# A change to a kernel

A Trainium2 kernel in Tile. Each change is traced through the code before it is run; then its result is given, and at the end why.

## The inputs

From the reference program:

~~~python
D_MODEL = 1024
BATCH = 1
SEQ = 512
DEPTH = 2
CHUNK = 64
Q_BLOCK = 128
N_MEM = 256
HEAD_DIM = 64
EPS = 1e-6
A_HEADS = D_MODEL // (2 * HEAD_DIM)
IDX_HEADS = 8
IDX_DIM = 64
TOPK_MAX = 256
B_VDIM = 2 * HEAD_DIM
B_HEADS = D_MODEL // (2 * B_VDIM)
C_HEADS = D_MODEL // HEAD_DIM
C_BAND = 9
REL_CLIP = 256
T5_BUCKETS = 32
T5_MAX_DIST = 128
T5_HEADS = A_HEADS + B_HEADS
M_HEADS = 4
M_DIM = 128
D_FF = 2816
kernel_name = 'hybrid_chunk_causal_encoder'
~~~

The reference program's inputs, by name, type and shape:

~~~text
x: float32 [1, 512, 1024]
mem: float32 [1, 256, 1024]
t5_bias: float32 [32, 12]
l0_ffn1_norm: float32 [1024]
l0_ffn1_wg: float32 [1024, 2816]
l0_ffn1_wu: float32 [1024, 2816]
l0_ffn1_wd: float32 [2816, 1024]
l0_mix_norm: float32 [1024]
l0_w_in: float32 [1024, 3656]
l0_a_q_norm: float32 [64]
l0_a_k_norm: float32 [64]
l0_idx_k_norm: float32 [64]
l0_b_q_norm: float32 [64]
l0_b_k_norm: float32 [64]
l0_b_lq1: float32 [64]
l0_b_lk1: float32 [64]
l0_b_lq2: float32 [64]
l0_b_lk2: float32 [64]
l0_b_subln: float32 [128]
l0_w_out: float32 [1024, 1024]
l0_mem_norm: float32 [1024]
l0_mem_src_norm: float32 [1024]
l0_mem_wq: float32 [1024, 512]
l0_mem_wkv: float32 [1024, 1024]
l0_mem_q_norm: float32 [128]
l0_mem_k_norm: float32 [128]
l0_mem_wo: float32 [512, 1024]
l0_ffn2_norm: float32 [1024]
l0_ffn2_wg: float32 [1024, 2816]
l0_ffn2_wu: float32 [1024, 2816]
l0_ffn2_wd: float32 [2816, 1024]
l1_ffn1_norm: float32 [1024]
l1_ffn1_wg: float32 [1024, 2816]
l1_ffn1_wu: float32 [1024, 2816]
l1_ffn1_wd: float32 [2816, 1024]
l1_mix_norm: float32 [1024]
l1_w_in: float32 [1024, 3072]
l1_c_q_norm: float32 [64]
l1_c_k_norm: float32 [64]
l1_c_rel_bias: float32 [513, 16]
l1_w_out: float32 [1024, 1024]
l1_mem_norm: float32 [1024]
l1_mem_src_norm: float32 [1024]
l1_mem_wq: float32 [1024, 512]
l1_mem_wkv: float32 [1024, 1024]
l1_mem_q_norm: float32 [128]
l1_mem_k_norm: float32 [128]
l1_mem_wo: float32 [512, 1024]
l1_ffn2_norm: float32 [1024]
l1_ffn2_wg: float32 [1024, 2816]
l1_ffn2_wu: float32 [1024, 2816]
l1_ffn2_wd: float32 [2816, 1024]
~~~

## The kernel

This version passes the check below. Parts that the changes do not touch are left out, as marked.

~~~python
import math
from contextlib import ExitStack
import numpy as np
import concourse.bass as bass
import concourse.tile as tile
from concourse import mybir
from concourse.masks import make_identity
F32 = mybir.dt.float32
F32R = mybir.dt.float32r
BF = mybir.dt.bfloat16
AF = mybir.ActivationFunctionType
OP = mybir.AluOpType
AX = mybir.AxisListType.X
PSUM = bass.MemoryType.PSUM
P = 128
S = 512
D = 1024
F = 2816
KB = D // P
FB = F // P
QB = S // P
NMEM = 256
EPS = 1e-6
BIG = 3.0e38
INADMISSIBLE = -3.0e38
TAKEN = -3.4e38
TAKEN_CUT = -3.2e38
MASK = -float(2.0 ** 99)
LAMBDA_INIT = 0.8 - 0.6 * math.exp(0.0)
L0_KINDS = [("iq", 0), ("bq", 0), ("bk", 0), ("bv", 0), ("aq", 0), ("ak", 0), ("av", 0)]
L1_KINDS = [("q", 0), ("k", 0), ("v", 0), ("q", 1), ("k", 1), ("v", 1)]
def step(gen, n=1):
    for _ in range(n):
        if gen is None or next(gen, "end") == "end":
            return False
    return True
def drain(gen):
    if gen is not None:
        for _ in gen:
            pass
class Encoder:
    def __init__(self, tc, ctx, I):
        self.tc, self.nc, self.I = tc, tc.nc, I
        nc = self.nc
        pool = lambda name, bufs, **kw: ctx.enter_context(tc.tile_pool(name=name, bufs=bufs, **kw))
        self.const = pool("const", 1)
        self.xp = pool("xp", 1)
        self.wp = pool("wp", 2)
# ... lines 49 to 51 left out
        self.ident = self.const.tile([P, P], F32, name="ident")
        make_identity(nc, self.ident)
        self.identb = self.const.tile([P, P], BF, name="identb")
        nc.vector.tensor_copy(self.identb, self.ident)
        self.ones = self.const.tile([P, 1], F32, name="ones")
        nc.vector.memset(self.ones, 1.0)
        self.mhalf = self.const.tile([P, 8], F32, name="mhalf")
        nc.vector.memset(self.mhalf, -0.5)
        cols = I["cols"].shape[1]
        self.cols = self.const.tile([P, cols], F32, name="cols")
        nc.sync.dma_start(self.cols, I["cols"])
        self.pflip = 0
        self.x = []
    def col(self, name):
        a, n = COLS[name]
        return self.cols[:, a:a + n]
    def bank(self, tag):
        return self.ps.tile([P, 512], F32, name="ps_" + tag, tag=tag)
    def bank2(self):
        self.pflip ^= 1
        return self.bank("pa" if self.pflip else "pb")
    def wload(self, src, n):
        nc = self.nc
        w = self.wp.tile([P, 1024], F32, name="wf", tag="wf")
        nc.sync.dma_start(w[:, :n], src)
        wh = self.wp.tile([P, 1024], F32R, name="wh", tag="wh")
        nc.scalar.activation(wh[:, :n], w[:, :n], AF.Copy)
        wl = self.wp.tile([P, 1024], F32R, name="wl", tag="wl")
        nc.vector.tensor_sub(wl[:, :n], w[:, :n], wh.bitcast(F32)[:, :n])
        return wh, wl
    def xtile(self):
        return self.xp.tile([P, S], F32, name="x", tag="x", bufs=KB)
    def park_x(self):
        self.parked = self.dram.tile([KB, P, S], F32, name="parked", tag="parked", bufs=2)
        for d in range(KB):
            self.nc.sync.dma_start(self.parked[d], self.x[d])
        self.x = None
        return [self.xtile() for _ in range(KB)]
    def load_x(self):
        for d in range(KB):
            t = self.xtile()
            self.nc.sync.dma_start(t, self.I["xT"][d * P:(d + 1) * P, :])
            self.x.append(t)
    def split_x(self, gain):
        nc, out = self.nc, []
        for k, x in enumerate(self.x):
            g = gain[:, k:k + 1]
            xh = self.xp.tile([P, S], F32R, name="xh", tag="xs", bufs=2 * KB)
            nc.scalar.activation(xh, x, AF.Copy, scale=g)
            xl = self.xp.tile([P, S], F32R, name="xl", tag="xs", bufs=2 * KB)
            nc.vector.scalar_tensor_tensor(xl, x, g, xh.bitcast(F32), op0=OP.mult, op1=OP.subtract)
            out.append((xh, xl))
        return out
    def rsqrt(self, out, v, n):
        self.nc.gpsimd.tensor_tensor(out, v, self.mhalf[:, :n], op=OP.pow)
    def stats(self, blocks, nb, pool):
        nc = self.nc
        acc = None
        for k, x in enumerate(blocks):
            sq = pool.tile([P, S], F32, name="sq", tag="sq", bufs=3)
            nc.scalar.activation(sq[:, :nb * P], x[:, :nb * P], AF.Square)
            if acc is None:
                acc = sq
            else:
                a2 = pool.tile([P, S], F32, name="sacc", tag="sq", bufs=3)
                nc.gpsimd.tensor_add(a2[:, :nb * P], acc[:, :nb * P], sq[:, :nb * P])
                acc = a2
        p = self.bank("pb")
        for i in range(nb):
            nc.tensor.matmul(p[:, i:i + 1], acc[:, i * P:(i + 1) * P], self.ones, start=True, stop=True)
        v = self.small.tile([P, 4], F32, name="v", tag="v")
        nc.vector.tensor_scalar(v[:, :nb], p[:, :nb], 1.0 / D, EPS, op0=OP.mult, op1=OP.add)
        r = self.small.tile([P, 4], F32, name="r", tag="r")
        self.rsqrt(r[:, :nb], v[:, :nb], nb)
        return v, r
    def ffn(self, pre):
        nc, I = self.nc, self.I
        with ExitStack() as ctx:
            hp = ctx.enter_context(self.tc.tile_pool(name=pre + "h", bufs=1))
            tp = ctx.enter_context(self.tc.tile_pool(name=pre + "t", bufs=2))
            xs = self.split_x(self.col(pre + "norm"))
            v, r = self.stats(self.x, QB, tp)
            p = self.bank("pa")
            for i in range(QB):
                nc.tensor.transpose(p[:, i * P:(i + 1) * P], r[:, i:i + 1].to_broadcast([P, P]), self.ident)
            R = tp.tile([P, S], F32, name="R", tag="R", bufs=1)
            nc.vector.tensor_copy(R, p)
            H = []
            for f in range(FB):
                pp = []
                for src in (I[pre + "wg"], I[pre + "wu"]):
                    wh, wl = self.wload(src[f], 1024)
                    p = self.bank2()
                    n = 0
                    for k in range(KB):
                        for a, b in ((wh, 0), (wl, 0), (wh, 1)):
                            nc.tensor.matmul(p, a[:, k * P:(k + 1) * P], xs[k][b], start=n == 0, stop=n == 3 * KB - 1)
                            n += 1
                    pp.append(p)
                gs = tp.tile([P, S], F32, name="gs", tag="gs")
                nc.vector.tensor_mul(gs, pp[0], R)
                t = tp.tile([P, S], F32, name="t", tag="t")
                nc.scalar.activation(t, gs, AF.Tanh, scale=0.5)
                w = tp.tile([P, S], F32, name="w", tag="t")
                nc.vector.scalar_tensor_tensor(w, t, 1.0, gs, op0=OP.add, op1=OP.mult)
                us = tp.tile([P, S], F32, name="us", tag="us")
                nc.vector.tensor_mul(us, pp[1], R)
                h = tp.tile([P, S], F32, name="h", tag="us")
                nc.vector.tensor_mul(h, w, us)
                hh = hp.tile([P, S], F32R, name="hh", tag="H", bufs=2 * FB)
                nc.scalar.activation(hh, h, AF.Copy)
                hl = hp.tile([P, S], F32R, name="hl", tag="H", bufs=2 * FB)
                nc.vector.tensor_sub(hl, h, hh.bitcast(F32))
                H.append((hh, hl))
            for d in range(KB):
                p = self.bank2()
                n = 0
                for c, nb in ((0, 8), (8, 8), (16, 6)):
                    wh, wl = self.wload(I[pre + "wd"][d, :, c * P:(c + nb) * P], nb * P)
                    for j in range(nb):
                        for a, b in ((wh, 0), (wl, 0), (wh, 1)):
                            nc.tensor.matmul(p, a[:, j * P:(j + 1) * P], H[c + j][b], start=n == 0, stop=n == 3 * FB - 1)
                            n += 1
                nc.vector.scalar_tensor_tensor(self.x[d], p, 0.25, self.x[d], op0=OP.mult, op1=OP.add)
    def out_proj(self, src, nk, parts, per, mp=None):
        nc = self.nc
        for d0 in range(0, KB, per):
            wh, wl = self.wload(src[d0 // per], per * nk * P)
            for dd in range(per):
                p = self.bank("pa")
                n = 0
                for k in range(nk):
                    o = (dd * nk + k) * P
                    for a, b in ((wh, 0), (wl, 0), (wh, 1)):
                        nc.tensor.matmul(p, a[:, o:o + P], parts[k][b], start=n == 0, stop=n == 3 * nk - 1)
                        n += 1
                if mp is None:
                    nc.vector.tensor_add(self.x[d0 + dd], p, self.x[d0 + dd])
                else:
                    old = mp.tile([P, S], F32, name="xr", tag="xr", bufs=2)
                    nc.sync.dma_start(old, self.parked[d0 + dd])
                    t = self.xtile()
                    nc.vector.tensor_add(t, p, old)
                    self.x.append(t)
    def gemm_nat(self, src, xs, nb=QB):
        nc = self.nc
        banks = [self.bank("pa") for _ in range(nb)]
        for kp in range(KB // 2):
            wh, wl = self.wload(src[kp], 1024)
            for kk in range(2):
                k = 2 * kp + kk
                for i in range(nb):
                    for a, b in ((0, wh), (0, wl), (1, wh)):
                        nc.tensor.matmul(banks[i], xs[k][a][:, i * P:(i + 1) * P], b[:, kk * 512:(kk + 1) * 512],
                                         start=(k == 0 and a == 0 and b is wh), stop=(k == KB - 1 and a == 1))
            yield None
        yield banks
    def head_norm(self, t, epsv, dh, mp):
        nc = self.nc
        h = 512 // dh
        sq = mp.tile([P, S], F32, name="sq", tag="sq", bufs=3)
        nc.scalar.activation(sq, t, AF.Square)
        ss = self.small.tile([P, 8], F32, name="ss", tag="ss", bufs=4)
        nc.vector.tensor_reduce(ss[:, :h], sq.rearrange("p (h d) -> p h d", d=dh), axis=AX, op=OP.add)
        nc.vector.tensor_scalar(ss[:, :h], ss[:, :h], 1.0 / dh, epsv, op0=OP.mult, op1=OP.add)
        f = self.small.tile([P, 8], F32, name="f", tag="f", bufs=4)
        self.rsqrt(f[:, :h], ss[:, :h], h)
        t3 = t.rearrange("p (h d) -> p h d", d=dh)
        nc.vector.tensor_mul(t3, t3, f[:, :h].unsqueeze(2).to_broadcast([P, h, dh]))
    def chunk(self, src, kind, xs, v, r, mp, nb=QB, dh=64):
        nc = self.nc
        banks = None
        for b in self.gemm_nat(src, xs, nb):
            if b is None:
                yield None
            banks = b
        out = []
        if kind == "v":
            for i in range(nb):
                t = mp.tile([P, 1024], F32R, name="vp", tag="vp", bufs=self.vbufs)
                t3 = t.rearrange("p (h d) -> p h d", d=2 * dh)
                p3 = banks[i].rearrange("p (h d) -> p h d", d=dh)
                nc.scalar.activation(t3[:, :, :dh], p3, AF.Copy, scale=r[:, i:i + 1])
                nc.vector.scalar_tensor_tensor(t3[:, :, dh:], p3, r[:, i:i + 1], t3.bitcast(F32)[:, :, :dh],
                                               op0=OP.mult, op1=OP.subtract)
                out.append(t)
        else:
            for i in range(nb):
                t = mp.tile([P, S], F32, name="qk", tag="qk", bufs=self.qkbufs)
                if i % 2 == 0:
                    nc.scalar.copy(t, banks[i])
                else:
                    nc.vector.tensor_copy(t, banks[i])
                out.append(t)
            if kind == "n":
                for i in range(nb):
                    self.head_norm(out[i], v[:, i:i + 1], dh, mp)
        yield out
    def eps_var(self, v, n):
        e = self.small.tile([P, 4], F32, name="epsv", tag="epsv")
        self.nc.vector.tensor_scalar(e[:, :n], v[:, :n], EPS, None, op0=OP.mult)
        return e
    def make_q(self, qn, j):
        nc = self.nc
        p = self.bank("pb")
        for i in range(QB):
            nc.tensor.transpose(p[:, i * P:(i + 1) * P], qn[i][:, j * P:(j + 1) * P], self.ident)
        out = []
        for z in (0, 1):
            rows = slice(z * 64, z * 64 + 64)
            qh, ql = self.qz[z]
            nc.scalar.copy(qh[rows, :], p[rows, :])
            nc.vector.tensor_sub(ql[rows, :], p[rows, :], qh.bitcast(F32)[rows, :])
            out.append((qh, ql))
        return out
    def make_k(self, kn, j, gcol, mp, tag="k"):
        nc = self.nc
        p = self.bank("pb")
        for i in range(QB):
            nc.tensor.transpose(p[:, i * P:(i + 1) * P], kn[i][:, j * P:(j + 1) * P], self.ident)
        kh = mp.tile([P, S], F32R, name="kh", tag=tag + "h")
        nc.scalar.activation(kh, p, AF.Copy, scale=gcol)
        kl = mp.tile([P, S], F32R, name="kl", tag=tag + "l")
        nc.vector.scalar_tensor_tensor(kl, p, gcol, kh.bitcast(F32), op0=OP.mult, op1=OP.subtract)
        return kh, kl
    def logits(self, q, k, z, masks=None, blocks=range(QB)):
        nc = self.nc
        out, shared = {}, None
# ... lines 280 to 295 left out
    def softmax_exp(self, lg, bias, mp):
        nc = self.nc
        m = self.small.tile([P, 4], F32, name="m", tag="m", bufs=4)
        rs = self.small.tile([P, 4], F32, name="rs", tag="rs", bufs=4)
        es = []
        for i in range(QB):
            n = (i + 1) * P
            bank, o = lg[i]
            e = mp.tile([P, n], F32, name="e%d" % i, tag="e%d" % i, bufs=self.ebufs)
# ... lines 305 to 307 left out
        rc = self.small.tile([P, 4], F32, name="rc", tag="rc", bufs=4)
# ... lines 309 to 321 left out
    PV = ((0, 0, 0, 0, 512), (1, 1, 0, 128, 384), (2, 2, 256, 256, 256), (3, 2, 0, 256, 256))
    def bias_tile(self, name, h, mp):
        b = mp.tile([P, S], F32, name="bias", tag="bias", bufs=2)
# ... lines 325 to 327 left out
    def attend64(self, qn, kn, vp, pairs, gcol, biasname, o_tiles, mp, masks=None):
        nc = self.nc
        pend = None
        def finish(st):
            es, rc, j, z, o = st
            for i in range(QB):
                nc.vector.tensor_scalar(es[i], es[i], rc[:, i:i + 1], None, op0=OP.mult)
            self.transpose_p(es)
            yield
            h = 2 * j + z
            p = self.bank("pb")
            c = 0
            for jb, pz, src, q0, n in self.PV:
                for t in self.pz[pz]:
                    nc.tensor.matmul(p[:, q0:q0 + n], vp[jb][:, h * P:(h + 1) * P], t[:, src:src + n],
                                     start=c == 0, stop=c == 7)
                    c += 1
            tmp = mp.tile([64, S], F32, name="ot", tag="ot", bufs=1)
            nc.scalar.copy(tmp, p[64:128, :])
            nc.vector.tensor_add(o[z * 64:z * 64 + 64, :], p[0:64, :], tmp)
        for j in pairs:
            q = self.make_q(qn, j)
            k = self.make_k(kn, j, gcol, mp)
            o = o_tiles[j]
            for z in (0, 1):
                bias = self.bias_tile(biasname, 2 * j + z, mp)
                lg = self.logits(q, k, z, masks() if masks is not None else None)
                st = self.softmax_exp(lg, bias, mp)
                yield
                if pend is not None:
                    yield from finish(pend)
                    yield
                pend = (st[0], st[1], j, z, o)
        yield from finish(pend)
        yield
    def attend_diff(self, qn, kn, vp, gcol, biasname, o_tiles, nlam, subln, mp):
        nc = self.nc
        pend = None
        def finish(st):
            e, h, o = st
            self.transpose_p(e)
            yield
            p = self.bank("pb")
            c = 0
            for jb, pz, src, q0, n in self.PV:
                vh = vp[jb][:, 2 * h * P:(2 * h + 1) * P]
                vl = vp[jb][:, (2 * h + 1) * P:(2 * h + 2) * P]
                th, tl = self.pz[pz]
                for a, t in ((vh, th), (vl, th), (vh, tl)):
                    nc.tensor.matmul(p[:, q0:q0 + n], a, t[:, src:src + n], start=c == 0, stop=c == 11)
                    c += 1
            nc.scalar.copy(o, p)
            sq = mp.tile([P, S], F32, name="osq", tag="sq", bufs=3)
            nc.scalar.activation(sq, o, AF.Square)
            yield
            p = self.bank("pb")
            for i in range(QB):
                nc.tensor.matmul(p[:, i:i + 1], sq[:, i * P:(i + 1) * P], self.ones, start=True, stop=True)
            vv = self.small.tile([P, 4], F32, name="ov", tag="ov")
            nc.vector.tensor_scalar(vv, p[:, 0:QB], 1.0 / P, EPS, op0=OP.mult, op1=OP.add)
            rr = self.small.tile([P, 4], F32, name="orr", tag="orr")
            self.rsqrt(rr, vv, QB)
            yield
            p = self.bank("pb")
            for i in range(QB):
                nc.tensor.transpose(p[:, i * P:(i + 1) * P], rr[:, i:i + 1].to_broadcast([P, P]), self.ident)
            nc.vector.scalar_tensor_tensor(o, o, subln, p, op0=OP.mult, op1=OP.mult)
        for h in range(4):
            q = self.make_q(qn, h)
            k = self.make_k(kn, h, gcol, mp)
            bias = self.bias_tile(biasname, 8 + h, mp)
            e0, r0 = self.softmax_exp(self.logits(q, k, 0), bias, mp)
            yield
            if pend is not None:
                yield from finish(pend)
                yield
            e1, r1 = self.softmax_exp(self.logits(q, k, 1), bias, mp)
            r1l = self.small.tile([P, 4], F32, name="r1l", tag="r1l")
            nc.vector.tensor_scalar(r1l, r1, nlam, None, op0=OP.mult)
            for i in range(QB):
                nc.vector.tensor_scalar(e1[i], e1[i], r1l[:, i:i + 1], None, op0=OP.mult)
                nc.vector.scalar_tensor_tensor(e1[i], e0[i], r0[:, i:i + 1], e1[i], op0=OP.mult, op1=OP.add)
            yield
            pend = (e1, h, o_tiles[h])
        yield from finish(pend)
        yield
    def index_select(self, iq, ikt, coef, masks, mp):
        nc = self.nc
        sc = {i: mp.tile([P, (i + 1) * P], F32, name="sc%d" % i, tag="sc%d" % i, bufs=1) for i in range(1, QB)}
        for j in range(4):
            q = self.make_q(iq, j)
            for z in (0, 1):
                h = 2 * j + z
                lg = self.logits(q, ikt, z, blocks=range(1, QB))
                for i in range(1, QB):
                    n = (i + 1) * P
                    bank, o = lg[i]
                    t = mp.tile([P, n], F32, name="rl%d" % i, tag="e%d" % i, bufs=self.ebufs)
                    nc.scalar.activation(t, bank[:, o:o + n], AF.Relu)
                    c = coef[:, i * 8 + h:i * 8 + h + 1]
                    if h == 0:
                        nc.vector.tensor_scalar(sc[i], t, c, 0.0, op0=OP.mult, op1=OP.add)
                    else:
                        nc.vector.scalar_tensor_tensor(sc[i], t, c, sc[i], op0=OP.mult, op1=OP.add)
                yield
        for i in range(1, QB):
            n = (i + 1) * P
            nc.vector.memset(sc[i][0:64, n - 64:n], INADMISSIBLE)
        for _ in range(16):
            for i in range(1, QB):
                m8 = self.small.tile([P, 8], F32, name="m8", tag="m8", bufs=4)
                nc.vector.max(m8, sc[i])
                nc.vector.match_replace(sc[i], m8, sc[i], TAKEN)
                yield
        for i in range(1, QB):
            n = (i + 1) * P
            mk = mp.tile([P, n], BF, name="mk%d" % i, tag="mk%d" % i, bufs=1)
            nc.vector.tensor_scalar(mk, sc[i], TAKEN_CUT, MASK, op0=OP.is_gt, op1=OP.mult)
            masks[i] = mk
        yield
    def index_keys(self, xs, v, r, epsv, mp):
        nc = self.nc
        wh, wl = self.wload(self.I["l0_w_ikw"], 1024)
        p = self.bank("pa")
        n = 0
        for k in range(KB):
            for a, b in ((wh, 0), (wl, 0), (wh, 1)):
                nc.tensor.matmul(p[0:72, :], a[:, k * P:k * P + 72], xs[k][b], start=n == 0, stop=n == 3 * KB - 1)
                n += 1
        raw = mp.tile([72, S], F32, name="ikraw", tag="sq", bufs=3)
        nc.scalar.copy(raw, p[0:72, :])
        p = self.bank("pa")
        for i in range(QB):
            nc.tensor.transpose(p[:, i * 72:(i + 1) * 72], raw[:, i * P:(i + 1) * P], self.ident[0:72, 0:72])
        nat = mp.tile([P, QB * 72], F32, name="iknat", tag="sq", bufs=3)
        nc.scalar.copy(nat, p[:, :QB * 72])
        n3 = nat.rearrange("p (i c) -> p i c", c=72)
        sq = mp.tile([P, QB * 64], F32, name="iksq", tag="sq", bufs=3)
        s3 = sq.rearrange("p (i c) -> p i c", c=64)
        nc.scalar.activation(s3, n3[:, :, 0:64], AF.Square)
        ss = self.small.tile([P, 4], F32, name="ikss", tag="ss", bufs=4)
        nc.vector.tensor_reduce(ss, s3, axis=AX, op=OP.add)
        nc.vector.scalar_tensor_tensor(ss, ss, 1.0 / 64, epsv, op0=OP.mult, op1=OP.add)
        f = self.small.tile([P, 4], F32, name="ikf", tag="f", bufs=4)
        self.rsqrt(f, ss, 4)
        kn = mp.tile([P, QB * P], F32, name="ikn", tag="sq", bufs=3)
        k3 = kn.rearrange("p (i c) -> p i c", c=P)
        for z in (0, 1):
            nc.vector.tensor_mul(k3[:, :, z * 64:z * 64 + 64], n3[:, :, 0:64], f.unsqueeze(2).to_broadcast([P, QB, 64]))
        r2 = self.small.tile([P, 4], F32, name="r2", tag="r2")
        nc.vector.scalar_tensor_tensor(r2, r, (64 ** -0.5) * (8 ** -0.5), r, op0=OP.mult, op1=OP.mult)
        coef = self.small.tile([P, 32], F32, name="coef", tag="coef", bufs=1)
        nc.vector.tensor_mul(coef.rearrange("p (i h) -> p i h", h=8), n3[:, :, 64:72],
                             r2.unsqueeze(2).to_broadcast([P, QB, 8]))
        ikt = self.make_k([kn[:, i * P:(i + 1) * P] for i in range(QB)], 0, self.col("l0_idx_k_norm"), mp, tag="ik")
        return ikt, coef
    def gain_col(self, q, k, scale):
        g = self.small.tile([P, 1], F32, name="gcol", tag="gcol", bufs=6)
        self.nc.vector.scalar_tensor_tensor(g, self.col(q), scale, self.col(k), op0=OP.mult, op1=OP.mult)
        return g
    def lam(self):
        nc = self.nc
        t = self.const.tile([P, 4 * 64], F32, name="lqk")
        nc.sync.dma_start(t, self.I["lqk"])
        d = self.const.tile([P, 8], F32, name="lam")
        s = self.const.tile([P, 128], F32, name="lqks")
        nc.vector.tensor_mul(s[:, 0:64], t[:, 0:64], t[:, 64:128])
        nc.vector.tensor_mul(s[:, 64:128], t[:, 128:192], t[:, 192:256])
        nc.vector.tensor_reduce(d[:, 0:2], s.rearrange("p (a c) -> p a c", c=64), axis=AX, op=OP.add)
        nc.scalar.activation(d[:, 2:4], d[:, 0:2], AF.Exp)
        nc.vector.tensor_sub(d[:, 4:5], d[:, 3:4], d[:, 2:3])
        nc.vector.tensor_scalar(d[:, 5:6], d[:, 4:5], -LAMBDA_INIT, None, op0=OP.add)
        return d[:, 5:6]
    def mem_kv(self, pre, mp):
        nc = self.nc
        gain = self.col(pre + "mem_src_norm")
        banks = [[self.bank("pa") for _ in range(2)] for _ in range(2)]
        tiles = []
        for k in range(KB):
            wh, wl = self.wload(self.I[pre + "mem_wkv"][k], 1024)
            m = mp.tile([P, NMEM], F32, name="mem", tag="mem", bufs=2)
            nc.sync.dma_start(m, self.I["memT"][k * P:(k + 1) * P, :])
            g = gain[:, k:k + 1]
            mh = mp.tile([P, NMEM], F32R, name="mh", tag="mh", bufs=2)
            nc.scalar.activation(mh, m, AF.Copy, scale=g)
            ml = mp.tile([P, NMEM], F32R, name="ml", tag="ml", bufs=2)
            nc.vector.scalar_tensor_tensor(ml, m, g, mh.bitcast(F32), op0=OP.mult, op1=OP.subtract)
            for i in range(2):
                for c in range(2):
                    for n, (a, b) in enumerate(((mh, wh), (mh, wl), (ml, wh))):
                        nc.tensor.matmul(banks[c][i], a[:, i * P:(i + 1) * P], b[:, c * 512:(c + 1) * 512],
                                         start=(k == 0 and n == 0), stop=(k == KB - 1 and n == 2))
            yield None
        kn, vp = [], []
        for i in range(2):
            t = mp.tile([P, S], F32, name="qk", tag="qk", bufs=self.qkbufs)
            nc.scalar.copy(t, banks[0][i])
            kn.append(t)
            t = mp.tile([P, 1024], F32R, name="vp", tag="vp", bufs=self.vbufs)
            t3 = t.rearrange("p (h d) -> p h d", d=256)
            p3 = banks[1][i].rearrange("p (h d) -> p h d", d=P)
            r = self.mem_r[:, i:i + 1]
            nc.scalar.activation(t3[:, :, :P], p3, AF.Copy, scale=r)
            nc.vector.scalar_tensor_tensor(t3[:, :, P:], p3, r, t3.bitcast(F32)[:, :, :P], op0=OP.mult, op1=OP.subtract)
            vp.append(t)
        for i in range(2):
            self.head_norm(kn[i], self.mem_epsv[:, i:i + 1], P, mp)
        gcol = self.gain_col(pre + "mem_q_norm", pre + "mem_k_norm", float(P) ** -0.5)
        kh = mp.tile([P, 4 * NMEM], F32R, name="mkh", tag="vp", bufs=self.vbufs)
        kl = mp.tile([P, 4 * NMEM], F32R, name="mkl", tag="vp", bufs=self.vbufs)
        for hp in range(2):
            p = self.bank("pb")
            for hh in range(2):
                for i in range(2):
                    h = 2 * hp + hh
                    nc.tensor.transpose(p[:, hh * 256 + i * P:hh * 256 + (i + 1) * P], kn[i][:, h * P:(h + 1) * P], self.ident)
            sl = slice(hp * 512, hp * 512 + 512)
            nc.scalar.activation(kh[:, sl], p, AF.Copy, scale=gcol)
            nc.vector.scalar_tensor_tensor(kl[:, sl], p, gcol, kh.bitcast(F32)[:, sl], op0=OP.mult, op1=OP.subtract)
        self.memkv = (kh, kl, vp)
        yield None
    def mem_stats(self):
        nc = self.nc
        with ExitStack() as ctx:
            mp = ctx.enter_context(self.tc.tile_pool(name="ms", bufs=2))
            blocks = []
            for k in range(KB):
                m = mp.tile([P, NMEM], F32, name="mem", tag="mem", bufs=4)
                nc.sync.dma_start(m, self.I["memT"][k * P:(k + 1) * P, :])
                blocks.append(m)
            v, r = self.stats(blocks, 2, mp)
            self.mem_r = self.const.tile([P, 2], F32, name="mem_r")
            nc.vector.tensor_copy(self.mem_r, r[:, 0:2])
            self.mem_epsv = self.const.tile([P, 2], F32, name="mem_epsv")
            nc.vector.tensor_scalar(self.mem_epsv, v[:, 0:2], EPS, None, op0=OP.mult)
    def xattn(self, pre, mp):
        nc, I = self.nc, self.I
        xs = self.split_x(self.col(pre + "mem_norm"))
        v, r = self.stats(self.x, QB, mp)
        epsv = self.eps_var(v, QB)
        qn = None
        for b in self.chunk(I[pre + "mem_wq"], "n", xs, epsv, r, mp, dh=P):
            qn = b
        kh, kl, vp = self.memkv
        parts = []
        pend = None
        def begin(h):
            p = self.bank("pb")
            for i in range(QB):
                nc.tensor.transpose(p[:, i * P:(i + 1) * P], qn[i][:, h * P:(h + 1) * P], self.ident)
            qh = mp.tile([P, S], F32R, name="xqh", tag="kh")
            nc.scalar.copy(qh, p)
            ql = mp.tile([P, S], F32R, name="xql", tag="kl")
            nc.vector.tensor_sub(ql, p, qh.bitcast(F32))
            m = self.small.tile([P, 4], F32, name="xm", tag="m", bufs=4)
            rs = self.small.tile([P, 4], F32, name="xrs", tag="rs", bufs=4)
            es = []
            kcol = slice(h * NMEM, (h + 1) * NMEM)
            for ip in range(2):
# ... lines 587 to 594 left out
                e = mp.tile([P, S], F32, name="xe", tag="e3", bufs=self.ebufs)
# ... lines 596 to 600 left out
            rc = self.small.tile([P, 4], F32, name="xrc", tag="rc", bufs=4)
            nc.vector.reciprocal(rc, rs)
            return es, rc, h
        def finish(st):
# ... lines 605 to 624 left out
            oh = self.xp.tile([P, S], F32R, name="oh", tag="xs", bufs=2 * KB)
            nc.scalar.copy(oh, p)
            ol = self.xp.tile([P, S], F32R, name="ol", tag="xs", bufs=2 * KB)
# ... lines 628 to 636 left out
    def open_mixer(self, ctx, pre):
        nc = self.nc
        mp = ctx.enter_context(self.tc.tile_pool(name=pre + "m", bufs=2))
        pair = lambda n, w: tuple(mp.tile([P, w], F32R, name=n + c, tag=n + c, bufs=1) for c in "hl")
        self.qz = [pair("qz%d" % z, S) for z in (0, 1)]
        self.pz = [pair("pz0", S), pair("pz1", 3 * P), pair("pz2", S)]
        for t in self.qz[0]:
            nc.gpsimd.memset(t[64:128, :].bitcast(F32), 0.0)
        for t in self.qz[1]:
            nc.gpsimd.memset(t[0:64, :].bitcast(F32), 0.0)
        for t in self.pz[2]:
            nc.gpsimd.memset(t[:, 0:P].bitcast(F32), 0.0)
        self.xpz = self.pz[2]
        return mp
    def mix_out(self, os, src, mp):
        nc = self.nc
        parts = []
        for o in os:
            oh = self.xp.tile([P, S], F32R, name="oh", tag="xs", bufs=2 * KB)
            nc.scalar.copy(oh, o)
            ol = self.xp.tile([P, S], F32R, name="ol", tag="xs", bufs=2 * KB)
            nc.vector.tensor_sub(ol, o, oh.bitcast(F32))
            parts.append((oh, ol))
        self.x = []
        self.out_proj(src, KB, parts, 1, mp)
    def run_chunk(self, gen, bg, n, last=False):
        out = None
        for c, b in enumerate(gen):
            step(bg, n)
            if last and c == KB // 2 - 1:
                drain(bg)
            out = b
        return out
    def mixer0(self):
        pre, I = "l0_", self.I
        with ExitStack() as ctx:
            self.qkbufs, self.vbufs, self.ebufs = 12, 8, 2
            mp = self.open_mixer(ctx, pre)
            xs = self.split_x(self.col(pre + "mix_norm"))
            v, r = self.stats(self.x, QB, mp)
            epsv = self.eps_var(v, QB)
            os = self.park_x()
            w = I[pre + "w_in"]
            nlam = self.lam()
            ga = self.gain_col(pre + "a_q_norm", pre + "a_k_norm", 64 ** -0.5)
            gb = self.gain_col(pre + "b_q_norm", pre + "b_k_norm", 64 ** -0.5)
            sub = self.small.tile([P, 1], F32, name="subg", tag="gcol", bufs=6)
            self.nc.vector.tensor_scalar(sub, self.col(pre + "b_subln"), 1.0 - LAMBDA_INIT, None, op0=OP.mult)
            ikt, coef = self.index_keys(xs, v, r, epsv, mp)
            iq = self.run_chunk(self.chunk(w[0], "raw", xs, epsv, r, mp), None, 0)
            masks = {}
            sel = self.index_select(iq, ikt, coef, masks, mp)
            bq = self.run_chunk(self.chunk(w[1], "n", xs, epsv, r, mp), sel, 2)
            bk = self.run_chunk(self.chunk(w[2], "n", xs, epsv, r, mp), sel, 3)
            bv = self.run_chunk(self.chunk(w[3], "v", xs, epsv, r, mp, dh=P), sel, 4)
            att = self.attend_diff(bq, bk, bv, gb, "bias0", os[4:], nlam, sub, mp)
            def both():
                alive = True
                while alive:
                    alive = step(att, 2)
                    alive = step(sel, 3) or alive
                    yield
            bg = both()
            aq = self.run_chunk(self.chunk(w[4], "n", xs, epsv, r, mp), bg, 1)
            av = self.run_chunk(self.chunk(w[6], "v", xs, epsv, r, mp), bg, 1)
            ak = self.run_chunk(self.chunk(w[5], "n", xs, epsv, r, mp), bg, 1, last=True)
            att = self.attend64(aq, ak, av, range(4), ga, "bias0", os[:4], mp, masks=lambda: masks)
            self.run_chunk(self.mem_kv(pre, mp), att, 3)
            drain(att)
            self.mix_out(os, I[pre + "w_out"], mp)
            self.xattn(pre, mp)
    def mixer1(self):
        pre, I = "l1_", self.I
        with ExitStack() as ctx:
            self.qkbufs, self.vbufs, self.ebufs = 12, 8, 2
            mp = self.open_mixer(ctx, pre)
            xs = self.split_x(self.col(pre + "mix_norm"))
            v, r = self.stats(self.x, QB, mp)
            epsv = self.eps_var(v, QB)
            os = self.park_x()
            w = I[pre + "w_in"]
            g = self.gain_col(pre + "c_q_norm", pre + "c_k_norm", 64 ** -0.5)
            att = None
            for half in (0, 1):
                q = self.run_chunk(self.chunk(w[3 * half], "n", xs, epsv, r, mp), att, 3)
                vv = self.run_chunk(self.chunk(w[3 * half + 2], "v", xs, epsv, r, mp), att, 3)
                k = self.run_chunk(self.chunk(w[3 * half + 1], "n", xs, epsv, r, mp), att, 3, last=True)
                att = self.attend64(q, k, vv, range(4), g, "bias1_%d" % half, os[4 * half:4 * half + 4], mp)
            self.run_chunk(self.mem_kv(pre, mp), att, 3)
            drain(att)
            self.mix_out(os, I[pre + "w_out"], mp)
            self.xattn(pre, mp)
    def run(self, out):
        self.load_x()
        self.mem_stats()
        for layer in (0, 1):
            self.ffn("l%d_ffn1_" % layer)
            (self.mixer0, self.mixer1)[layer]()
            self.ffn("l%d_ffn2_" % layer)
        for d in range(KB):
            self.nc.sync.dma_start(out[d * P:(d + 1) * P, :], self.x[d])
COLS = {}
def _layout(inp):
    a = {k: np.asarray(v) for k, v in inp.items()}
    out = {}
    def blocks(w):
        k, n = w.shape
        return np.ascontiguousarray(w.reshape(k // P, P, n // P, P).transpose(2, 1, 0, 3).reshape(n // P, P, k))
# ... lines 745 to 750 left out
    cols, n = [], 0
    def col(name, v):
        nonlocal n
        COLS[name] = (n, v.shape[1])
        n += v.shape[1]
        cols.append(v)
    for l in (0, 1):
        pre = "l%d_" % l
# ... lines 759 to 767 left out
        for g in ("a_q_norm", "a_k_norm", "idx_k_norm", "b_q_norm", "b_k_norm") if l == 0 else ("c_q_norm", "c_k_norm"):
            col(pre + g, np.tile(a[pre + g], 2).reshape(1, P).T)
# ... lines 770 to 794 left out
    out["bias1_1"] = np.ascontiguousarray(b1[8:])
    return out
def kernel(**inputs):
    import concourse.bacc as bacc
    from concourse.bass_utils import run_bass_kernel_spmd
    arrays = _layout(inputs)
    nc = bacc.Bacc("TRN2", target_bir_lowering=False, num_devices=1)
    I = {k: nc.dram_tensor(k, v.shape, mybir.dt.from_np(v.dtype), kind="ExternalInput").ap() for k, v in arrays.items()}
    out = nc.dram_tensor("yT", (D, S), F32, kind="ExternalOutput").ap()
    with tile.TileContext(nc) as tc:
        with ExitStack() as ctx:
            Encoder(tc, ctx, I).run(out)
    res = run_bass_kernel_spmd(nc, [arrays], core_ids=[0])
    return np.ascontiguousarray(res.results[0]["yT"].T)[None]
~~~

## The check

Each version is built for the chip and then run in the instruction-level simulator with its race detector on. The run must end, and the outputs must be finite and agree with the reference within bounds. A version can fail by a data race, a semaphore race, a deadlock, NaN or inf, wrong values, a read of memory that it has not written, or a refusal by the build. The simulator fills memory that was never written with NaN and refuses most reads of bytes that still belong to an earlier tile. Tile gives a tile its slot at its first write; tiles of one tag take their slots in the order in which the code first writes them, while other ready work may be reordered; a deadlock over slots is found when the kernel is built. The race detector takes semaphore waits and drains, with what follows from them, as order. Queue order serves between TensorE's matmuls and transposes, except in the row-tile case below; on another engine it does not order a compute instruction's write after an earlier compute instruction's read, whatever the distance. It also counts as data races, when nothing orders them, two engines on one PSUM bank and 32-partition quadrant, reads included; two matmuls from different row tiles of one tiling mode into one bank and quadrant; and two Pool instructions in which different Q7 cores both read or both write the same 16 partitions, the cores being counted from each operand's start partition. A wait on an engine's compute instruction covers its earlier compute instructions. Most reads of SBUF or PSUM bytes last written under another tensor's name are refused, padding included.

## Change 1, to the kernel above

~~~diff
--- before.py
+++ after.py
@@ -92,30 +92,36 @@
             t = self.xtile()
             self.nc.sync.dma_start(t, self.I["xT"][d * P:(d + 1) * P, :])
             self.x.append(t)
-    def split_x(self, gain):
-        nc, out = self.nc, []
-        for k, x in enumerate(self.x):
-            g = gain[:, k:k + 1]
-            xh = self.xp.tile([P, S], F32R, name="xh", tag="xs", bufs=2 * KB)
-            nc.scalar.activation(xh, x, AF.Copy, scale=g)
-            xl = self.xp.tile([P, S], F32R, name="xl", tag="xs", bufs=2 * KB)
-            nc.vector.scalar_tensor_tensor(xl, x, g, xh.bitcast(F32), op0=OP.mult, op1=OP.subtract)
-            out.append((xh, xl))
-        return out
+            self.made(d, t)
+    def split(self, x, g):
+        nc = self.nc
+        xh = self.xp.tile([P, S], F32R, name="xh", tag="xs", bufs=2 * KB)
+        nc.scalar.activation(xh, x, AF.Copy, scale=g)
+        xl = self.xp.tile([P, S], F32R, name="xl", tag="xs", bufs=2 * KB)
+        nc.vector.scalar_tensor_tensor(xl, x, g, xh.bitcast(F32), op0=OP.mult, op1=OP.subtract)
+        return xh, xl
+    def square(self, acc, x, n):
+        nc = self.nc
+        if acc is None:
+            acc = self.xp.tile([P, S], F32, name="acc", tag="acc", bufs=1)
+            nc.scalar.activation(acc[:, :n], x, AF.Square)
+        else:
+            sq = self.xp.tile([P, S], F32, name="sq", tag="sq", bufs=2)
+            nc.scalar.activation(sq[:, :n], x, AF.Square)
+            nc.gpsimd.tensor_add(acc[:, :n], acc[:, :n], sq[:, :n])
+        return acc
+    def made(self, k, x):
+        if k == 0:
+            self.xs, self.acc = [], None
+            self.norm = self.norms.pop(0) if self.norms else None
+        if self.norm is None:
+            return
+        self.xs.append(self.split(x, self.col(self.norm)[:, k:k + 1]))
+        self.acc = self.square(self.acc, x, S)
     def rsqrt(self, out, v, n):
         self.nc.gpsimd.tensor_tensor(out, v, self.mhalf[:, :n], op=OP.pow)
-    def stats(self, blocks, nb, pool):
-        nc = self.nc
-        acc = None
-        for k, x in enumerate(blocks):
-            sq = pool.tile([P, S], F32, name="sq", tag="sq", bufs=3)
-            nc.scalar.activation(sq[:, :nb * P], x[:, :nb * P], AF.Square)
-            if acc is None:
-                acc = sq
-            else:
-                a2 = pool.tile([P, S], F32, name="sacc", tag="sq", bufs=3)
-                nc.gpsimd.tensor_add(a2[:, :nb * P], acc[:, :nb * P], sq[:, :nb * P])
-                acc = a2
+    def stats(self, acc, nb):
+        nc = self.nc
         p = self.bank("pb")
         for i in range(nb):
             nc.tensor.matmul(p[:, i:i + 1], acc[:, i * P:(i + 1) * P], self.ones, start=True, stop=True)
@@ -129,13 +135,8 @@
         with ExitStack() as ctx:
             hp = ctx.enter_context(self.tc.tile_pool(name=pre + "h", bufs=1))
             tp = ctx.enter_context(self.tc.tile_pool(name=pre + "t", bufs=2))
-            xs = self.split_x(self.col(pre + "norm"))
-            v, r = self.stats(self.x, QB, tp)
-            p = self.bank("pa")
-            for i in range(QB):
-                nc.tensor.transpose(p[:, i * P:(i + 1) * P], r[:, i:i + 1].to_broadcast([P, P]), self.ident)
-            R = tp.tile([P, S], F32, name="R", tag="R", bufs=1)
-            nc.vector.tensor_copy(R, p)
+            xs, acc = self.xs, self.acc
+            R = None
             H = []
             for f in range(FB):
                 pp = []
@@ -148,6 +149,13 @@
                             nc.tensor.matmul(p, a[:, k * P:(k + 1) * P], xs[k][b], start=n == 0, stop=n == 3 * KB - 1)
                             n += 1
                     pp.append(p)
+                if R is None:
+                    v, r = self.stats(acc, QB)
+                    p = self.bank2()
+                    for i in range(QB):
+                        nc.tensor.transpose(p[:, i * P:(i + 1) * P], r[:, i:i + 1].to_broadcast([P, P]), self.ident)
+                    R = tp.tile([P, S], F32, name="R", tag="R", bufs=1)
+                    nc.vector.tensor_copy(R, p)
                 gs = tp.tile([P, S], F32, name="gs", tag="gs")
                 nc.vector.tensor_mul(gs, pp[0], R)
                 t = tp.tile([P, S], F32, name="t", tag="t")
@@ -173,6 +181,7 @@
                             nc.tensor.matmul(p, a[:, j * P:(j + 1) * P], H[c + j][b], start=n == 0, stop=n == 3 * FB - 1)
                             n += 1
                 nc.vector.scalar_tensor_tensor(self.x[d], p, 0.25, self.x[d], op0=OP.mult, op1=OP.add)
+                self.made(d, self.x[d])
     def out_proj(self, src, nk, parts, per, mp=None):
         nc = self.nc
         for d0 in range(0, KB, per):
@@ -186,21 +195,23 @@
                         nc.tensor.matmul(p, a[:, o:o + P], parts[k][b], start=n == 0, stop=n == 3 * nk - 1)
                         n += 1
                 if mp is None:
-                    nc.vector.tensor_add(self.x[d0 + dd], p, self.x[d0 + dd])
+                    t = self.x[d0 + dd]
+                    nc.vector.tensor_add(t, p, t)
                 else:
                     old = mp.tile([P, S], F32, name="xr", tag="xr", bufs=2)
                     nc.sync.dma_start(old, self.parked[d0 + dd])
                     t = self.xtile()
                     nc.vector.tensor_add(t, p, old)
                     self.x.append(t)
+                self.made(d0 + dd, t)
     def gemm_nat(self, src, xs, nb=QB):
         nc = self.nc
         banks = [self.bank("pa") for _ in range(nb)]
         for kp in range(KB // 2):
             wh, wl = self.wload(src[kp], 1024)
-            for kk in range(2):
-                k = 2 * kp + kk
-                for i in range(nb):
+            for i in range(nb):
+                for kk in range(2):
+                    k = 2 * kp + kk
                     for a, b in ((0, wh), (0, wl), (1, wh)):
                         nc.tensor.matmul(banks[i], xs[k][a][:, i * P:(i + 1) * P], b[:, kk * 512:(kk + 1) * 512],
                                          start=(k == 0 and a == 0 and b is wh), stop=(k == KB - 1 and a == 1))
@@ -209,7 +220,7 @@
     def head_norm(self, t, epsv, dh, mp):
         nc = self.nc
         h = 512 // dh
-        sq = mp.tile([P, S], F32, name="sq", tag="sq", bufs=3)
+        sq = self.xp.tile([P, S], F32, name="sq", tag="sq", bufs=2)
         nc.scalar.activation(sq, t, AF.Square)
         ss = self.small.tile([P, 8], F32, name="ss", tag="ss", bufs=4)
         nc.vector.tensor_reduce(ss[:, :h], sq.rearrange("p (h d) -> p h d", d=dh), axis=AX, op=OP.add)
@@ -218,7 +229,7 @@
         self.rsqrt(f[:, :h], ss[:, :h], h)
         t3 = t.rearrange("p (h d) -> p h d", d=dh)
         nc.vector.tensor_mul(t3, t3, f[:, :h].unsqueeze(2).to_broadcast([P, h, dh]))
-    def chunk(self, src, kind, xs, v, r, mp, nb=QB, dh=64):
+    def chunk(self, src, kind, xs, vr, mp, nb=QB, dh=64):
         nc = self.nc
         banks = None
         for b in self.gemm_nat(src, xs, nb):
@@ -226,6 +237,11 @@
                 yield None
             banks = b
         out = []
+        if kind == "raw":
+            v = r = None
+        else:
+            v, r = vr = vr if isinstance(vr, tuple) else self.var_rstd(vr)
+            self.vr = vr
         if kind == "v":
             for i in range(nb):
                 t = mp.tile([P, 1024], F32R, name="vp", tag="vp", bufs=self.vbufs)
@@ -238,19 +254,17 @@
         else:
             for i in range(nb):
                 t = mp.tile([P, S], F32, name="qk", tag="qk", bufs=self.qkbufs)
-                if i % 2 == 0:
-                    nc.scalar.copy(t, banks[i])
-                else:
-                    nc.vector.tensor_copy(t, banks[i])
+                nc.scalar.copy(t, banks[i])
                 out.append(t)
             if kind == "n":
                 for i in range(nb):
                     self.head_norm(out[i], v[:, i:i + 1], dh, mp)
         yield out
-    def eps_var(self, v, n):
+    def var_rstd(self, acc):
+        v, r = self.stats(acc, QB)
         e = self.small.tile([P, 4], F32, name="epsv", tag="epsv")
-        self.nc.vector.tensor_scalar(e[:, :n], v[:, :n], EPS, None, op0=OP.mult)
-        return e
+        self.nc.vector.tensor_scalar(e, v, EPS, None, op0=OP.mult)
+        return e, r
     def make_q(self, qn, j):
         nc = self.nc
         p = self.bank("pb")
@@ -377,7 +391,7 @@
                     nc.tensor.matmul(p[:, q0:q0 + n], a, t[:, src:src + n], start=c == 0, stop=c == 11)
                     c += 1
             nc.scalar.copy(o, p)
-            sq = mp.tile([P, S], F32, name="osq", tag="sq", bufs=3)
+            sq = self.xp.tile([P, S], F32, name="osq", tag="sq", bufs=2)
             nc.scalar.activation(sq, o, AF.Square)
             yield
             p = self.bank("pb")
@@ -445,7 +459,7 @@
             nc.vector.tensor_scalar(mk, sc[i], TAKEN_CUT, MASK, op0=OP.is_gt, op1=OP.mult)
             masks[i] = mk
         yield
-    def index_keys(self, xs, v, r, epsv, mp):
+    def index_keys(self, xs, acc, mp):
         nc = self.nc
         wh, wl = self.wload(self.I["l0_w_ikw"], 1024)
         p = self.bank("pa")
@@ -454,15 +468,16 @@
             for a, b in ((wh, 0), (wl, 0), (wh, 1)):
                 nc.tensor.matmul(p[0:72, :], a[:, k * P:k * P + 72], xs[k][b], start=n == 0, stop=n == 3 * KB - 1)
                 n += 1
-        raw = mp.tile([72, S], F32, name="ikraw", tag="sq", bufs=3)
+        epsv, r = vr = self.var_rstd(acc)
+        raw = self.xp.tile([72, S], F32, name="ikraw", tag="sq", bufs=2)
         nc.scalar.copy(raw, p[0:72, :])
         p = self.bank("pa")
         for i in range(QB):
             nc.tensor.transpose(p[:, i * 72:(i + 1) * 72], raw[:, i * P:(i + 1) * P], self.ident[0:72, 0:72])
-        nat = mp.tile([P, QB * 72], F32, name="iknat", tag="sq", bufs=3)
+        nat = self.xp.tile([P, QB * 72], F32, name="iknat", tag="sq", bufs=2)
         nc.scalar.copy(nat, p[:, :QB * 72])
         n3 = nat.rearrange("p (i c) -> p i c", c=72)
-        sq = mp.tile([P, QB * 64], F32, name="iksq", tag="sq", bufs=3)
+        sq = self.xp.tile([P, QB * 64], F32, name="iksq", tag="sq", bufs=2)
         s3 = sq.rearrange("p (i c) -> p i c", c=64)
         nc.scalar.activation(s3, n3[:, :, 0:64], AF.Square)
         ss = self.small.tile([P, 4], F32, name="ikss", tag="ss", bufs=4)
@@ -470,7 +485,7 @@
         nc.vector.scalar_tensor_tensor(ss, ss, 1.0 / 64, epsv, op0=OP.mult, op1=OP.add)
         f = self.small.tile([P, 4], F32, name="ikf", tag="f", bufs=4)
         self.rsqrt(f, ss, 4)
-        kn = mp.tile([P, QB * P], F32, name="ikn", tag="sq", bufs=3)
+        kn = self.xp.tile([P, QB * P], F32, name="ikn", tag="sq", bufs=2)
         k3 = kn.rearrange("p (i c) -> p i c", c=P)
         for z in (0, 1):
             nc.vector.tensor_mul(k3[:, :, z * 64:z * 64 + 64], n3[:, :, 0:64], f.unsqueeze(2).to_broadcast([P, QB, 64]))
@@ -480,7 +495,7 @@
         nc.vector.tensor_mul(coef.rearrange("p (i h) -> p i h", h=8), n3[:, :, 64:72],
                              r2.unsqueeze(2).to_broadcast([P, QB, 8]))
         ikt = self.make_k([kn[:, i * P:(i + 1) * P] for i in range(QB)], 0, self.col("l0_idx_k_norm"), mp, tag="ik")
-        return ikt, coef
+        return ikt, coef, vr
     def gain_col(self, q, k, scale):
         g = self.small.tile([P, 1], F32, name="gcol", tag="gcol", bufs=6)
         self.nc.vector.scalar_tensor_tensor(g, self.col(q), scale, self.col(k), op0=OP.mult, op1=OP.mult)
@@ -550,23 +565,21 @@
         nc = self.nc
         with ExitStack() as ctx:
             mp = ctx.enter_context(self.tc.tile_pool(name="ms", bufs=2))
-            blocks = []
+            acc = None
             for k in range(KB):
                 m = mp.tile([P, NMEM], F32, name="mem", tag="mem", bufs=4)
                 nc.sync.dma_start(m, self.I["memT"][k * P:(k + 1) * P, :])
-                blocks.append(m)
-            v, r = self.stats(blocks, 2, mp)
+                acc = self.square(acc, m, NMEM)
+            v, r = self.stats(acc, 2)
             self.mem_r = self.const.tile([P, 2], F32, name="mem_r")
             nc.vector.tensor_copy(self.mem_r, r[:, 0:2])
             self.mem_epsv = self.const.tile([P, 2], F32, name="mem_epsv")
             nc.vector.tensor_scalar(self.mem_epsv, v[:, 0:2], EPS, None, op0=OP.mult)
     def xattn(self, pre, mp):
         nc, I = self.nc, self.I
-        xs = self.split_x(self.col(pre + "mem_norm"))
-        v, r = self.stats(self.x, QB, mp)
-        epsv = self.eps_var(v, QB)
+        xs, acc = self.xs, self.acc
         qn = None
-        for b in self.chunk(I[pre + "mem_wq"], "n", xs, epsv, r, mp, dh=P):
+        for b in self.chunk(I[pre + "mem_wq"], "n", xs, acc, mp, dh=P):
             qn = b
         kh, kl, vp = self.memkv
         parts = []
@@ -672,9 +685,7 @@
         with ExitStack() as ctx:
             self.qkbufs, self.vbufs, self.ebufs = 12, 8, 2
             mp = self.open_mixer(ctx, pre)
-            xs = self.split_x(self.col(pre + "mix_norm"))
-            v, r = self.stats(self.x, QB, mp)
-            epsv = self.eps_var(v, QB)
+            xs, acc = self.xs, self.acc
             os = self.park_x()
             w = I[pre + "w_in"]
             nlam = self.lam()
@@ -682,13 +693,13 @@
             gb = self.gain_col(pre + "b_q_norm", pre + "b_k_norm", 64 ** -0.5)
             sub = self.small.tile([P, 1], F32, name="subg", tag="gcol", bufs=6)
             self.nc.vector.tensor_scalar(sub, self.col(pre + "b_subln"), 1.0 - LAMBDA_INIT, None, op0=OP.mult)
-            ikt, coef = self.index_keys(xs, v, r, epsv, mp)
-            iq = self.run_chunk(self.chunk(w[0], "raw", xs, epsv, r, mp), None, 0)
+            ikt, coef, vr = self.index_keys(xs, acc, mp)
+            iq = self.run_chunk(self.chunk(w[0], "raw", xs, vr, mp), None, 0)
             masks = {}
             sel = self.index_select(iq, ikt, coef, masks, mp)
-            bq = self.run_chunk(self.chunk(w[1], "n", xs, epsv, r, mp), sel, 2)
-            bk = self.run_chunk(self.chunk(w[2], "n", xs, epsv, r, mp), sel, 3)
-            bv = self.run_chunk(self.chunk(w[3], "v", xs, epsv, r, mp, dh=P), sel, 4)
+            bq = self.run_chunk(self.chunk(w[1], "n", xs, vr, mp), sel, 2)
+            bk = self.run_chunk(self.chunk(w[2], "n", xs, vr, mp), sel, 3)
+            bv = self.run_chunk(self.chunk(w[3], "v", xs, vr, mp, dh=P), sel, 4)
             att = self.attend_diff(bq, bk, bv, gb, "bias0", os[4:], nlam, sub, mp)
             def both():
                 alive = True
@@ -697,9 +708,9 @@
                     alive = step(sel, 3) or alive
                     yield
             bg = both()
-            aq = self.run_chunk(self.chunk(w[4], "n", xs, epsv, r, mp), bg, 1)
-            av = self.run_chunk(self.chunk(w[6], "v", xs, epsv, r, mp), bg, 1)
-            ak = self.run_chunk(self.chunk(w[5], "n", xs, epsv, r, mp), bg, 1, last=True)
+            aq = self.run_chunk(self.chunk(w[4], "n", xs, vr, mp), bg, 1)
+            av = self.run_chunk(self.chunk(w[6], "v", xs, vr, mp), bg, 1)
+            ak = self.run_chunk(self.chunk(w[5], "n", xs, vr, mp), bg, 1, last=True)
             att = self.attend64(aq, ak, av, range(4), ga, "bias0", os[:4], mp, masks=lambda: masks)
             self.run_chunk(self.mem_kv(pre, mp), att, 3)
             drain(att)
@@ -710,27 +721,28 @@
         with ExitStack() as ctx:
             self.qkbufs, self.vbufs, self.ebufs = 12, 8, 2
             mp = self.open_mixer(ctx, pre)
-            xs = self.split_x(self.col(pre + "mix_norm"))
-            v, r = self.stats(self.x, QB, mp)
-            epsv = self.eps_var(v, QB)
+            xs, acc = self.xs, self.acc
             os = self.park_x()
             w = I[pre + "w_in"]
             g = self.gain_col(pre + "c_q_norm", pre + "c_k_norm", 64 ** -0.5)
-            att = None
+            att = vr = None
             for half in (0, 1):
-                q = self.run_chunk(self.chunk(w[3 * half], "n", xs, epsv, r, mp), att, 3)
-                vv = self.run_chunk(self.chunk(w[3 * half + 2], "v", xs, epsv, r, mp), att, 3)
-                k = self.run_chunk(self.chunk(w[3 * half + 1], "n", xs, epsv, r, mp), att, 3, last=True)
+                q = self.run_chunk(self.chunk(w[3 * half], "n", xs, vr or acc, mp), att, 3)
+                vr = self.vr
+                vv = self.run_chunk(self.chunk(w[3 * half + 2], "v", xs, vr, mp), att, 3)
+                k = self.run_chunk(self.chunk(w[3 * half + 1], "n", xs, vr, mp), att, 3, last=True)
                 att = self.attend64(q, k, vv, range(4), g, "bias1_%d" % half, os[4 * half:4 * half + 4], mp)
             self.run_chunk(self.mem_kv(pre, mp), att, 3)
             drain(att)
             self.mix_out(os, I[pre + "w_out"], mp)
             self.xattn(pre, mp)
     def run(self, out):
+        self.norms = ["l%d_%s_norm" % (l, n) for l in (0, 1) for n in ("ffn1", "mix", "mem", "ffn2")]
         self.load_x()
-        self.mem_stats()
         for layer in (0, 1):
             self.ffn("l%d_ffn1_" % layer)
+            if layer == 0:
+                self.mem_stats()
             (self.mixer0, self.mixer1)[layer]()
             self.ffn("l%d_ffn2_" % layer)
         for d in range(KB):
@@ -801,7 +813,7 @@
     nc = bacc.Bacc("TRN2", target_bir_lowering=False, num_devices=1)
     I = {k: nc.dram_tensor(k, v.shape, mybir.dt.from_np(v.dtype), kind="ExternalInput").ap() for k, v in arrays.items()}
     out = nc.dram_tensor("yT", (D, S), F32, kind="ExternalOutput").ap()
-    with tile.TileContext(nc) as tc:
+    with tile.TileContext(nc, schedule_with_timeline_sim=True) as tc:
         with ExitStack() as ctx:
             Encoder(tc, ctx, I).run(out)
     res = run_bass_kernel_spmd(nc, [arrays], core_ids=[0])
~~~

### Trace

1. The hunks in order.
 - `load_x`: adds `self.made(d, t)`.
 - `split_x` becomes `split`, `square` and `made`: xp tag "xs" (16 slots), new xp tag "acc" (`bufs=1`), xp tag "sq" (`bufs=2`).
 - `stats(acc, nb)`: takes a finished accumulator; keeps bank "pb" and small tags "v" and "r".
 - `ffn`: takes `self.xs, self.acc`; stats and R move after the first pair of projections; R uses `bank2()`; `made` follows each residual add.
 - `out_proj`: `made(d0 + dd, t)` after each block.
 - `gemm_nat`: loops over i and kk exchanged.
 - `head_norm`, `attend_diff`, `index_keys`: "sq" moves from mp (3 slots) to xp (2 slots).
 - `chunk`, `var_rstd`, `xattn`, `mixer0`, `mixer1`: variance computed late and passed as `vr`.
 - `mem_stats`: uses `square`, and runs after layer 0's ffn1.
 - `run`: list of norms; `TileContext` gets `schedule_with_timeline_sim=True`.

2. Space. xp gains 2 KiB ("acc") and 4 KiB ("sq") per partition: 6144 bytes. Each mixer pool loses three 2048-byte "sq" slots, 6144 bytes, and each ffn `tp` loses the same, as does "ms". The sums in those phases do not grow.

3. `gemm_nat`. Does a bank lose its start? For kp=0, i=0 the order is k=0 (three matmuls), then k=1 (three), then i=1. In each bank the first matmul is k=0, a=0, b=wh with start=True, and the last is k=7, a=1 with stop. The Trainium skill states that `first_mm` clears the whole bank's bits; each group has a bank to itself. Closed.

4. Norm order. `made(0, ...)` pops: load_x takes l0_ffn1, ffn1's down projection l0_mix, mix_out l0_mem, xattn's projection l0_ffn2, ffn2's down projection l1_ffn1, and so on. The eighth name, l1_ffn2, is popped in layer 1's xattn. The final ffn2 finds an empty list and returns. Each consumer takes its own norm. Closed by `self.norms.pop(0) if self.norms else None`.

5. `square`. The first block writes acc on ScalarE, and the later ones write sq and then add on GpSimd with `acc[:, :n], acc[:, :n], sq[:, :n]`. All operands are in SBUF, start at partition 0 and have equal shapes, so each Q7 core stays on its own 16 partitions. Tile orders the in-place chain. The mem case writes and reads only 256 columns: `stats(acc, 2)` reads columns 0..255. No unwritten read.

6. "xs" in `mix_out`. Parts fill 16 slots, and `made(0, t)` asks for a 17th while blocks d=1..7 still read the parts. Is that a cycle? Those matmuls need weights, "pa", "xr" and an x tile, none of which needs a later "xs" tile. The split of block 0 waits while the remaining matmuls are scheduled as other ready work; after d=7 all parts are released. In ffn the old xs are last read in the f loop, before the down projection. No cycle.

7. `index_keys` with two "sq" slots. raw takes one and nat the other; iksq takes raw's after the transposes. ikn is written while nat is still read by `n3[:, :, 0:64]` and later by coef. iksq is released after `tensor_reduce`, so a free-pool allocation gives ikn that slot. No cycle under free-pool allocation.

8. ffn's first trip. pp holds one "pa" and one "pb" bank, stats asks for another "pb" and R for another bank by `bank2()`. `gemm_nat` holds four "pa" banks at once, so "pa" has at least four. The count of "pb" banks is in the omitted part of `__init__`, so this is not decided here.

9. "acc", one slot. Its first tiles in code order are:
 - A0, from load_x, last read by ffn1's stats.
 - A1, from ffn1's down projection d=0, stored in `self.acc`.
 - A2, from `mem_stats`: `acc = None`, then `self.square(acc, m, NMEM)`.
 - A3, from mix_out.
 
 A1 is created by `made(0, self.x[0])` under l0_mix and receives additions up to d=7. Who reads A1 last? Not ffn1. mixer0 takes `xs, acc = self.xs, self.acc`, and `index_keys(xs, acc, mp)` calls `self.var_rstd(acc)`, whose stats matmuls read `acc[:, i * P:(i + 1) * P]`. That call lies after `mem_stats` in the program.

10. So A2's first write, `nc.scalar.activation(acc[:, :n], x, AF.Square)` for k=0, needs the only slot, which stays with A1 until the four stats matmuls of `index_keys` have run. Can the scheduler run those matmuls first, as in step 6?

11. Test of that escape. The matmuls of `index_keys` need A1 (complete) and a "pb" bank p2. `mem_stats` calls `stats(acc, 2)` earlier, and that asks for a "pb" bank p1. Tiles of one tag are first written in code order, so p2's first write cannot precede p1's, however many slots "pb" has. p1 is first written by a matmul whose operand is `acc[:, 0:128]` of A2, and A2 has no slot. The escape fails:
 - A2's first write waits for A1's release;
 - A1's release waits for the matmuls into p2;
 - p2's first write comes after p1's;
 - p1's first write reads A2.
 
 The circle is closed.

12. Does the move of `mem_stats` behind ffn1 open it? Placed after load_x, it would have met A0 still unread by ffn1; placed after ffn1, it meets A1 unread by mixer0. `made` always leaves the next norm's accumulator live between sublayers. In the earlier kernel, stats used pool tiles consumed in the same call, so no accumulator outlived a call.

13. Remaining places. In `xattn` and later, each accumulator is read by its consumer before the next `made(0, ...)` in code, so "acc" turns over without a cycle. `chunk` with "raw" uses neither v nor r. In mixer1 `vr or acc` passes acc at half 0 and the tuple at half 1; `self.vr` is set by the "n" chunk before the read. `var_rstd` reads all four columns of v, all written because nb=4. These close.

14. Weighing. The layout, values and initialised reads hold where the lines are printed. The "acc" circle in steps 9 to 11 depends on one printed `bufs=1`, the program order of `mem_stats` and `index_keys`, and the tag-order rule. It does not depend on timing or on the hidden bank counts, and a change of scheduling mode does not supply a second slot. It should be met while the schedule is built, before any value is computed. The forecast is a deadlock over slots.

Verdict before the run: it deadlocks (chance of passing: 6 in 100).

### Result

The version deadlocked.

~~~text
DeadlockException: Deadlock detected!
Tile acc_2600 (needed by I-2601, InstActivation from kernel.py::107) is waiting for a slot of tag 'acc' (without tag= or offset=, a tile's tag is its name) of pool 'xp' (bufs=1); all of that tag's slots are held by acc_1940.
Tile sq_2614 (needed by I-2615, InstActivation from kernel.py::110) is waiting for a slot of tag 'sq' (without tag= or offset=, a tile's tag is its name) of pool 'xp' (bufs=2); all of that tag's slots are held by sq_2604, sq_2609.
Tile mem_2627 (needed by I-2628, InstDMACopy from kernel.py::571) is waiting for a slot of tag 'mem' (without tag= or offset=, a tile's tag is its name) of pool 'ms' (bufs=4); all of that tag's slots are held by mem_2598, mem_2612, mem_2617, mem_2622.
Tile wh_2841 (needed by I-2842, InstActivation from kernel.py::78) is waiting for a slot of tag 'wh' (without tag= or offset=, a tile's tag is its name) of pool 'wp' (bufs=2); all of that tag's slots are held by wh_2781, wh_2811.
Tile wf_2911 (needed by I-2912, InstDMACopy from kernel.py::76) is waiting for a slot of tag 'wf' (without tag= or offset=, a tile's tag is its name) of pool 'wp' (bufs=2); all of that tag's slots are held by wf_2839, wf_2869.
If the tiles on a line above must be live at the same time, raise bufs= for their tag or give some of them another tag.
  line 816, in kernel: with tile.TileContext(nc, schedule_with_timeline_sim=True) as tc:
~~~

## Trying a fix

Steps 9 to 11 found this fault: acc_2600 is their A2, first written by I-2601 in `square` for `mem_stats`, and acc_1940 is A1, which holds the one slot of tag 'acc' in pool 'xp'. The lines on sq_2614, mem_2627, wh_2841 and the last, wf_2911, are likely the backlog.

~~~diff
--- before.py
+++ after.py
@@ -101,8 +101,8 @@
         nc.vector.scalar_tensor_tensor(xl, x, g, xh.bitcast(F32), op0=OP.mult, op1=OP.subtract)
         return xh, xl
-    def square(self, acc, x, n):
+    def square(self, acc, x, n, pool):
         nc = self.nc
         if acc is None:
-            acc = self.xp.tile([P, S], F32, name="acc", tag="acc", bufs=1)
+            acc = pool.tile([P, S], F32, name="acc", tag="acc", bufs=1)
             nc.scalar.activation(acc[:, :n], x, AF.Square)
         else:
@@ -118,5 +118,5 @@
             return
         self.xs.append(self.split(x, self.col(self.norm)[:, k:k + 1]))
-        self.acc = self.square(self.acc, x, S)
+        self.acc = self.square(self.acc, x, S, self.xp)
     def rsqrt(self, out, v, n):
         self.nc.gpsimd.tensor_tensor(out, v, self.mhalf[:, :n], op=OP.pow)
@@ -570,5 +570,5 @@
                 m = mp.tile([P, NMEM], F32, name="mem", tag="mem", bufs=4)
                 nc.sync.dma_start(m, self.I["memT"][k * P:(k + 1) * P, :])
-                acc = self.square(acc, m, NMEM)
+                acc = self.square(acc, m, NMEM, mp)
             v, r = self.stats(acc, 2)
             self.mem_r = self.const.tile([P, 2], F32, name="mem_r")
~~~

The memory accumulator takes a slot in pool "ms", so its squares and stats no longer wait for A1. Every later "acc" tile in xp follows its predecessor's reader in code. The new slot costs 2048 bytes, against 6144 that "ms" lost, and no mixer or ffn pool grows. That acc_1940 got the slot shows ffn1's stats had enough banks. Left over are faults in the mixers that the early deadlock hid, with two "sq" slots and left-out lines; success is likely. Chance of passing: 82 in 100.

The patched version passed the check.

The pass confirms that a slot of its own for the memory accumulator opens the circle, with the mixers behind it; the patched version was not run on a chip. The patch cures the fault and keeps the whole change, for 2048 bytes in "ms". That later "acc" tiles follow their readers leans on left-out `xattn` lines.

## Why change 1 failed

The rule that decides the case is slot lifetime together with tag order: a slot frees only after its tile's last access, here a read, and tiles of one tag are first written in code order. The first half is in the message. The second comes from the check's text, and the "pb" edge rests on it, for the message prints no such link. Before the change, `stats` built its sum in the caller's pool and consumed it in the same call.

On a chip. The build stops while the instructions are being ordered, so no program exists and nothing reaches a chip.

The trace in hindsight. Steps 9 to 11 decided it, and they hold. The pass, with only the memory accumulator's pool changed, bears out steps 6 and 7, which found no cycle over "xs" or the two "sq" slots, and shows that the "pb" count left open in step 8 suffices. The failing message showed an "sq" wait too, but both holders are squares that `mem_stats` had still to add into its unallocated accumulator, so step 7 stands. Steps 4 and 13 lean on left-out `xattn` lines for the `out_proj` call that pops l0_ffn2 and l1_ffn2.

To carry over. When a per-call temporary becomes a one-slot tile carried to a later consumer, list every tile of that tag first written between its making and its last read. Then check whether another tag's first-write order, such as a PSUM bank's, stops that last read from being scheduled earlier.
